# A change to a kernel

A Trainium2 kernel in Tile. Each change is traced through the code before it is run; then its result is given, and at the end why.

## The inputs

From the reference program:

~~~python
D_MODEL = 1024
BATCH = 1
SEQ = 2048
DEPTH = 1
DEC_BATCH = 8
DEC_SEQ = 16
PAST_LEN = 512
CHUNK = 64
M_HEADS = 4
M_HEAD_DIM = 128
M_WIDTH = M_HEADS * M_HEAD_DIM
A_Q_HEADS = 8
A_KV_HEADS = 2
A_HEAD_DIM = 64
A_GROUP = A_Q_HEADS // A_KV_HEADS
A_WIDTH = A_Q_HEADS * A_HEAD_DIM
KV_WIDTH = A_KV_HEADS * A_HEAD_DIM
MIX_WIDTH = M_WIDTH + A_WIDTH
IN_WIDTH = 4 * M_WIDTH + 2 * M_HEADS + A_WIDTH + 2 * KV_WIDTH
WINDOW = 128
WIN_CHUNKS = WINDOW // CHUNK
ROPE_THETA = 10000.0
D_FF = 2816
UP_WIDTH = 2 * D_FF
CONV_W = 3
LN_EPS = 1e-5
DEEPNORM_ALPHA = (2 * DEPTH) ** 0.25
DEEPNORM_BETA = (8 * DEPTH) ** -0.25
kernel_name = 'hybrid_mlstm_swa_convffn_stream_step'
_drawn_inputs = setup_inputs
def setup_inputs(seed: int = 0) -> dict:
    key = jax.random.key(seed)
    ks = jax.random.split(key, 24)
    def nrm(k, shape, scale):
        return jax.random.normal(k, shape, jnp.float32) * scale
    return {
        'x_prompt': nrm(ks[0], (BATCH, SEQ, D_MODEL), 1.0),
        'x_sample': nrm(ks[1], (DEC_BATCH, DEC_SEQ, D_MODEL), 1.0),
        'state_mlstm_C': nrm(ks[2], (DEPTH, DEC_BATCH, M_HEADS, M_HEAD_DIM, M_HEAD_DIM), 0.3),
        'state_mlstm_n': nrm(ks[3], (DEPTH, DEC_BATCH, M_HEADS, M_HEAD_DIM), 0.3),
        'state_mlstm_m': nrm(ks[4], (DEPTH, DEC_BATCH, M_HEADS), 1.0),
        'cache_swa_k': nrm(ks[5], (DEPTH, DEC_BATCH, WINDOW, A_KV_HEADS, A_HEAD_DIM), 1.0),
        'cache_swa_v': nrm(ks[6], (DEPTH, DEC_BATCH, WINDOW, A_KV_HEADS, A_HEAD_DIM), 1.0),
        'state_conv': nrm(ks[7], (DEPTH, DEC_BATCH, CONV_W - 1, UP_WIDTH), 1.0),
        'w_in': nrm(ks[8], (DEPTH, D_MODEL, IN_WIDTH), D_MODEL ** -0.5),
        'b_igate': nrm(ks[9], (DEPTH, M_HEADS), 0.1),
        'b_fgate': jnp.linspace(3.0, 6.0, M_HEADS, dtype=jnp.float32)[None, :] + nrm(ks[10], (DEPTH, M_HEADS), 0.1),
        'g_mlstm_norm': 1.0 + nrm(ks[11], (DEPTH, M_WIDTH), 0.02),
        'attn_sinks': nrm(ks[12], (DEPTH, A_Q_HEADS), 0.5),
        'w_out': nrm(ks[13], (DEPTH, MIX_WIDTH, D_MODEL), MIX_WIDTH ** -0.5 * DEEPNORM_BETA),
        'ln1_g': 1.0 + nrm(ks[14], (DEPTH, D_MODEL), 0.02),
        'ln1_b': nrm(ks[15], (DEPTH, D_MODEL), 0.02),
        'w_up': nrm(ks[16], (DEPTH, D_MODEL, UP_WIDTH), D_MODEL ** -0.5),
        'w_conv': nrm(ks[17], (DEPTH, CONV_W, UP_WIDTH), CONV_W ** -0.5),
        'b_conv': nrm(ks[18], (DEPTH, UP_WIDTH), 0.02),
        'w_down': nrm(ks[19], (DEPTH, D_FF, D_MODEL), D_FF ** -0.5 * DEEPNORM_BETA),
        'ln2_g': 1.0 + nrm(ks[20], (DEPTH, D_MODEL), 0.02),
        'ln2_b': nrm(ks[21], (DEPTH, D_MODEL), 0.02),
    }
def setup_inputs(seed=0):
    import zlib
    import numpy as np
    out = dict(_drawn_inputs(seed))
    spreads = {}
    factors = {'g_mlstm_norm': 21.665,
     'attn_sinks': 200.0,
     'ln1_g': 2.758,
     'ln1_b': 2.75,
     'b_conv': 6.948,
     'ln2_g': 25.864,
     'ln2_b': 24.016,
     'cache_swa_k': 6.852,
     'cache_swa_v': 5.457}
    for name, (base, spread) in spreads.items():
        noise = np.random.default_rng([zlib.crc32(name.encode()), seed]).standard_normal(out[name].shape)
        drawn = base * np.exp(spread * noise) if base else spread * noise
        out[name] = __import__('jax').numpy.asarray(drawn.astype(out[name].dtype))
    for name, factor in factors.items():
        out[name] = (out[name] * factor).astype(out[name].dtype)
    return out
~~~

## The kernel

This version passes the check below. Parts that the changes do not touch are left out, as marked.

~~~python
from contextlib import ExitStack, nullcontext
import numpy as np
import concourse.bass as bass
import concourse.tile as tile
from concourse import mybir
F32 = mybir.dt.float32
F32R = mybir.dt.float32r
AF = mybir.ActivationFunctionType
ALU = mybir.AluOpType
AX = mybir.AxisListType
P = 128
D = 1024
KD = D // P
SEQ = 2048
DB = 8
# ... lines 16 to 19 left out
MH = 4
# ... lines 21 to 24 left out
ALPHA = 2.0 ** 0.25
KSCALE = float(np.float32(128.0 ** -0.5))
# ... lines 27 to 30 left out
WB = 4
# ... lines 32 to 35 left out
HT = 2 * P
# ... lines 37 to 43 left out
DUNITS = [range(k, min(k + 2, NK2)) for k in range(0, NK2, 2)]
def _consts():
# ... lines 46 to 55 left out
    half = 32
    inv = (np.float32(10000.0) ** (-np.arange(half, dtype=np.float32) / np.float32(half))).astype(np.float32)
# ... lines 58 to 60 left out
    c["rope"] = rp.reshape(NT, P, 3, half).transpose(1, 0, 2, 3)
# ... lines 62 to 71 left out
def _layout(i):
# ... lines 73 to 76 left out
    a["xq"] = x[:SEQ].reshape(4, 2, HT, 2, 4, P).transpose(0, 3, 1, 5, 4, 2)
# ... lines 78 to 80 left out
    qk = [np.concatenate([w[:, c:c + HT], w[:, 512 + c:512 + c + HT]], 1) for c in (0, HT)]
    wi = np.stack([*qk, qa, w[:, 1536:2048], w[:, 1024:1536]], 0)
    a["wi"] = wi.reshape(NG, 2, 4, P, 2, HT).transpose(0, 4, 1, 3, 2, 5)
# ... lines 84 to 113 left out
def _results(r):
    C = np.ascontiguousarray
    y = r["y"].reshape(TOK, D)
    cp, cs = r["cn_p"], r["cn_s"]
    return (
        C(y[:SEQ].reshape(1, SEQ, D)), C(y[SEQ:].reshape(DB, DS, D)),
        C(cp[:, :, :128].transpose(1, 0, 2)[None, None]), C(cp[:, :, 128].T[None, None]),
        C(r["m_p"].reshape(1, 1, MH)),
        C(r["kv_p"][:, :128].reshape(1, 1, P, 2, 64)), C(r["kv_p"][:, 128:].reshape(1, 1, P, 2, 64)),
        C(r["conv_p"].transpose(2, 1, 0).reshape(1, 1, 2, 2 * FF)),
        C(cs[:, :, :, :128].transpose(2, 1, 0, 3)[None]), C(cs[:, :, :, 128].transpose(2, 1, 0)[None]),
        C(r["m_s"].T[None]),
        C(r["kv_s"][:, :128].reshape(1, DB, DS, 2, 64)), C(r["kv_s"][:, 128:].reshape(1, DB, DS, 2, 64)),
        C(r["conv_s"].transpose(2, 3, 1, 0).reshape(1, DB, 2, 2 * FF)),
# ... lines 128 to 162 left out
class Prog:
    def __init__(self, tc, a):
        self.tc, self.nc, self.a = tc, tc.nc, a
    def pool(self, name, bufs=1, space=None, **kw):
# ... lines 167 to 171 left out
    def split(self, hi, lo, src):
        nc = self.nc
        nc.scalar.copy(hi, src)
        nc.vector.tensor_sub(lo, src, hi.bitcast(F32))
    def mm3(self, out, ah, al, bh, bl, start, stop):
        mm = self.nc.tensor.matmul
        mm(out, ah, bh, start=start, stop=False)
        mm(out, ah, bl, start=False, stop=False)
        mm(out, al, bh, start=False, stop=stop)
    def run(self):
        PS = bass.MemoryType.PSUM
        nb = len(OBLOCKS)
        with ExitStack() as es:
# ... lines 185 to 188 left out
            self.cp = es.enter_context(self.pool("const"))
            self.dp = es.enter_context(self.pool("dram", space=bass.MemoryType.DRAM))
            es.enter_context(self.tc.manual_schedule(engines={mybir.EngineType.PE}))
            self.setup()
            self.wp = es.enter_context(self.pool("wsb"))
            self.dps = es.enter_context(self.pool("dps", 3, PS))
# ... lines 195 to 223 left out
            for i, _ in enumerate(dense):
                if i >= 8:
                    next(first, None)
                if i == 21:
                    self.f_tokens(0, 1, "t1", "t3", 7, "t2", 6)
# ... lines 229 to 249 left out
    def setup(self):
# ... lines 251 to 258 left out
        self.zws = [[dp.tile([1 if g < KEPT else 2, P, 4, HT], F32, name=f"zws{g}_{i}") for i in range(4)] for g in range(NG)]
# ... lines 260 to 269 left out
    def warm_up(self):
        z = self.wp.tile([P, 512], F32R, name="zero", tag="wlo", bufs=WB)
        raw = self.wp.tile([P, 512], F32, name="zraw", tag="wraw", bufs=4)
# ... lines 273 to 279 left out
    def i_begin(self):
# ... lines 281 to 307 left out
        for i in it:
            if i[0] == "p":
                uq.append(i)
# ... lines 311 to 315 left out
        self.us = self.ur = 0
# ... lines 317 to 324 left out
        self.raws.append([None, False])
    def release(self, n):
        self.halves[1] += n
    def half(self, shape):
        n = self.halves[0]
        self.halves[0] += 1
        if self.extra is not None:
            e = (n - self.extra) % (2 * WB + 2)
            if e < 2:
                return self.wx.tile(shape, F32R, name="w", tag="wex", bufs=2)
        self.turn = 1 - self.turn
        return self.wp.tile(shape, F32R, name="w", tag=("wlo", "whi")[self.turn], bufs=WB)
# ... lines 337 to 339 left out
    def raw_slot(self, shape):
        e = [self.wp.tile(shape, F32, name="wraw", tag="wraw", bufs=4), False]
        self.raws.append(e)
# ... lines 343 to 351 left out
    def next_raw(self):
# ... lines 353 to 363 left out
        if u[0] == "p":
            _, b, g, s = u
            quad = {1: (0, 0), 2: (0, 1), 7: (1, 0), 6: (1, 1), 4: (1, 1)}
            if b == 0:
# ... lines 368 to 373 left out
                if (g, s) == (1, 1):
                    e = self.raw_of[g, quad[s]] = [self.tp.tile([P, 4, HT], F32, name="wraw", tag="qk", bufs=2), False]
# ... lines 376 to 379 left out
                else:
                    e = self.raw_slot([P, 4, HT])
# ... lines 382 to 385 left out
            else:
                self.raw_of[u] = e = self.raw_slot([P, 4, HT])
# ... lines 388 to 400 left out
    def next_split(self):
        V = self.nc.vector
        if self.us >= self.ur:
            return False
        u = self.uq[self.us]
# ... lines 406 to 408 left out
        self.us += 1
        if u[0] == "g":
            e = self.raw_of.pop(u)
            w = self.half([P, 2, 2, 288])[:, :, :, :264]
# ... lines 413 to 417 left out
        hi, lo = [self.half([P, 1152 if at else 1024])[:, at:at + 1024] for _ in range(2)]
# ... lines 419 to 430 left out
    def split_first(self, g, s, hi, lo):
        nc, V = self.nc, self.nc.vector
# ... lines 433 to 451 left out
        if n > 1:
# ... lines 453 to 456 left out
            for h, l, src, k in ((xh, xl, x, 0), (xh, xl, x, 1), (hv, lv, fv, 0), (hv, lv, fv, 1),
                                 (hv, lv, fv, 2), (xh, xl, x, 2), (hv, lv, fv, 3), (xh, xl, x, 3)):
                with self.tc.issue_after(after) if after else nullcontext():
                    after = nc.scalar.copy(h[:, k], src[:, k]).ins
# ... lines 461 to 474 left out
    def x_slot(self, s):
        return [self.xp.tile([P, 4, HT], F32R, name=n, tag=f"{n}{s}", bufs=1) for n in ("oh", "ol")]
    def x_raw(self, q):
        return self.xp.tile([P, 4, HT], F32, name="xr", tag=f"xr{q}", bufs=1)
# ... lines 479 to 482 left out
    def x_steps(self, b, *steps):
        nc, V = self.nc, self.nc.vector
        r = lambda q: self.xr[b, q]
        for s in steps:
            if s == "t3":
                self.spare = False
                self.xt = e = self.raw_slot([P, 4, HT]) if b else [self.tp.tile([P, 4, HT], F32, name="xt", tag="qk", bufs=2), False]
                V.tensor_sub(e[0], r(4), r(2))
            elif s == "t2":
                V.tensor_add(self.xt[0], self.xt[0], r(1))
            elif s == "t4":
                V.tensor_sub(r(4), r(3), self.xt[0])
                self.xt[1] = True
            elif s == "t1":
                V.tensor_sub(r(2), r(2), r(1))
            else:
                x = self.xt[0] if s in (7, 6) else r({1: 1, 2: 3, 3: 4, "b12": 2, 5: 2, 4: 4}[s])
                self.hx[b, s] = h, l = self.x_slot(4 if s == "b12" else s)
                nc.scalar.copy(h, x)
                V.tensor_sub(l, x, h.bitcast(F32))
    def x_single(self, *steps):
        nc, V = self.nc, self.nc.vector
        raw = self.single_raw
        for i in steps:
# ... lines 507 to 510 left out
            nc.scalar.copy(t[:, 0], src)
            V.tensor_sub(t[:, 1], src, t[:, 0].bitcast(F32))
        self.hs[5] = self.hs[1]
    def i_first_weights(self):
        for q in ((0, 0), (1, 0), (1, 1), (0, 1)):
            self.raw_of[0, q] = self.raw_slot([P, 4, HT])
    def i_dense(self):
# ... lines 518 to 525 left out
        for k in (slice(0, 2), slice(2, 4)):
# ... lines 527 to 549 left out
        begin = {("p", 0, 0, 1): ["b12"], ("p", 0, 0, 2): [3], ("p", 0, 1, 1): ["t3", 7],
                 ("t", 0, 0, -1): ["t2", 6], ("t", 0, 2, -1): ["t1", 5, "t4"]}
        self.sb, self.trans = {}, None
        passages = [{1: ["load"], 7: ["t3", 7], 6: ["t2", 6], 3: [3, "t4"], 4: ["b12", "t1"]},
                    {1: ["load"], 6: ["t3"], 7: [7, "t2"], 5: [6], 3: [3, "t4"], 4: ["b12", "t1"]}]
        sums = 0
        after = None
        for item in self.items:
# ... lines 558 to 600 left out
            behind = self.i_after(b, g, s)
# ... lines 602 to 619 left out
            with self.tc.issue_after(behind) if behind and b == 0 else nullcontext():
# ... lines 621 to 632 left out
    def i_product(self, b, g, s):
        mm = self.nc.tensor.matmul
        ps = self.ib[{1: 0, 2: 0, 6: 1, 5: 1, 3: 1, 7: 2, 4: 2}[s]]
# ... lines 636 to 638 left out
        for c, k0 in pairs:
            m = slice(c * P, c * P + P)
            o = ps[:, c * HT:(c + 1) * HT]
            for k in (k0, k0 + 1):
                for i, (w, x) in enumerate(((wh, hh), (wh, hl), (wl, hh))):
                    l, r = (w[:, k, m], x[:, k]) if g < 2 else (x[:, k, m], w[:, k])
                    mm(o, l, r, start=s in (1, 7) and c == k == i == 0, stop=k == 3 and i == 2, skip_group_check=True)
            yield 645
        if b == 0 and s in (1, 2, 5, 4):
            if s == 1:
                self.sb[g] = self.bank([P, 512], "psx")
            o = self.sb[g][:, :HT] if s in (1, 2) else self.sb[g][:, HT:]
            xh, xl = self.hs[s][:, 0], self.hs[s][:, 1]
            for k in range(4):
                for i, (w, x) in enumerate(((wh, xh), (wh, xl), (wl, xh))):
                    mm(o, x[:, k], w[:, k], start=s == 1 and k == i == 0, stop=s in (2, 4) and k == 3 and i == 2, skip_group_check=True)
                if k % 2:
                    yield 645
    def i_direct(self, b, ti, e, ps):
        mm = self.nc.tensor.matmul
        for k in range(KD):
# ... lines 660 to 662 left out
            else:
                s = slice(ti % 2 * P, ti % 2 * P + P)
                xh, xl = [t[:, k % 4, s] for t in self.hx[b, (1, 2, "b12", 3)[ti // 2 * 2 + k // 4]]]
            o = ps[:, :264]
            for i, (x, w) in enumerate(((xh, wh), (xh, wl), (xl, wh))):
                mm(o, x, w, start=k == i == 0, stop=k == KD - 1 and i == 2, skip_group_check=True)
            if k % 2:
                yield 645
    def i_keys(self, b, ti, ps):
# ... lines 672 to 674 left out
        nc.scalar.copy(kv, ps[:, 8:264])
        nc.scalar.copy(self.gates[b][:, ti, :], ps[:, :8])
        self.rope(kv[:, :P], t, 1, nc.vector)
        nc.sync.dma_start(self.zkv[t], kv)
    def i_store(self, b, g, i, j, ev):
        nc = self.nc
        v = ev.rearrange("p (c m) -> p c m", c=2)
        if g < 2:
            f = 4 * i + 2 * g
            nc.sync.dma_start(self.zqk[b][f:f + 2, :, j * HT:(j + 1) * HT].rearrange("f p m -> p f m"), v)
        else:
            z = (self.zqa, self.zog, self.zv)[g - 2]
            for c in range(2):
                nc.sync.dma_start(z[IBLOCKS[b][2 * j + c]][:, i * HT:(i + 1) * HT], v[:, c])
    def i_out(self, b, g, i, j, src):
# ... lines 690 to 694 left out
        elif not i:
            nc.scalar.copy(ev, src)
# ... lines 697 to 699 left out
    def i_after(self, b, g, s):
        nc, V = self.nc, self.nc.vector
        A, B, C = self.ib
        copy = lambda d, x: nc.scalar.activation(d, x, AF.Copy, scale=KSCALE) if g < 2 else nc.scalar.copy(d, x)
        def add(u):
            if g < 2:
                V.scalar_tensor_tensor(u, C, KSCALE, u, op0=ALU.mult, op1=ALU.add)
            else:
                V.tensor_add(u, C, u)
        if s == 1 and g == 0:
            return nc.scalar.copy(B, A).ins
        elif s == 6:
            self.u2 = self.zev()
            copy(self.u2, B)
        elif s == 2:
            self.i_out(b, g, 0, 0, A)
        elif s == 5:
            u4 = self.zev()
            copy(u4, B)
            add(u4)
            self.i_out(b, g, 1, 1, u4)
        elif s == 4:
            add(self.u2)
            self.i_out(b, g, 1, 0, self.u2)
            if b == 0:
                self.i_batch(g)
        elif s == 3:
            self.i_out(b, g, 0, 1, B)
            if g + 1 < NG:
                nc.scalar.copy(B, A)
    def i_batch(self, g):
        nc = self.nc
        ps = self.sb.pop(g)
        t = NPT
        ev = self.zev()
        if g == 2:
            nc.scalar.copy(ev, ps)
# ... lines 737 to 739 left out
        if g < 2:
            nc.scalar.copy(ev[:, :HT], ps[:, :HT])
            nc.scalar.activation(ev[:, HT:], ps[:, HT:], AF.Copy, scale=KSCALE)
# ... lines 743 to 747 left out
        else:
            nc.scalar.copy(ev, ps)
        nc.sync.dma_start((self.zog, self.zv)[g - 3][t], ev)
    def i_transposes(self):
# ... lines 752 to 754 left out
        ps = self.bank([P, 4, P], "pxt")
# ... lines 756 to 758 left out
        nc.scalar.copy(out, ps.rearrange("p a b -> p (a b)"))
        z = self.zqk[0][:, :, 4 * P:]
        for i in range(2):
            nc.sync.dma_start(z[4 * i + 2 * g:4 * i + 2 * g + 2].rearrange("f p m -> p f m"),
                              out[:, i * HT:(i + 1) * HT].rearrange("p (f m) -> p f m", f=2))
    def d_sums(self, k, step):
        nc, V = self.nc, self.nc.vector
# ... lines 766 to 771 left out
        if step == 1:
            l, r = slice(0, 512), slice(512, D)
# ... lines 774 to 780 left out
    def rope(self, A, t, nt, adder):
        V = self.nc.vector
        n = A.shape[-1]
        B = self.mp.tile([P, 512], F32, name="rb", tag="rb", bufs=1)[:, :n]
        r, i0 = self.angles[t]
        cos, ms, sin = [r[:, i0:i0 + nt, i:i + 1, :] for i in range(3)]
        w = A.rearrange("p (t x d) -> p t x d", t=nt, d=32)
        h = lambda z, s: z.rearrange("p (t h s d) -> p t h s d", t=nt, s=2, d=32)[:, :, :, s]
        over = lambda z: z.to_broadcast([P, nt, n // (64 * nt), 32])
        V.tensor_mul(h(B, 0), h(A, 1), over(ms))
        V.tensor_mul(h(B, 1), h(A, 0), over(sin))
        V.tensor_mul(w, w, cos.to_broadcast([P, nt, n // (32 * nt), 32]))
        adder.tensor_add(A, A, B)
# ... lines 794 to 800 left out
    def x_pair(self, b, p):
# ... lines 802 to 811 left out
        nc.scalar.copy(h, raw)
        (nc.gpsimd if b < nb - 1 and p % 2 else nc.vector).tensor_sub(l, raw, h.bitcast(F32))
        self.xs.setdefault(b, []).extend((h[:, i], l[:, i]) for i in range(2))
    def group(self, b, tiles, u0, last):
# ... lines 816 to 820 left out
        for r in rounds:
            ps = {i: self.dps.tile([P, 512], F32, name="dps", tag="dps") for i in r}
            for k in range(KD):
# ... lines 824 to 826 left out
                for i in r:
                    s = slice(i * P, i * P + P)
# ... lines 829 to 837 left out
    def bank(self, shape, name):
        self.chains.ask(HOLDS.get(name, 3500))
        return self.tps.tile(shape, F32, name=name, tag="tb")
    def t_setup(self):
        nc, a, tp = self.nc, self.a, self.tp
        def ld(n):
            t = self.one("k_" + n, list(a[n].shape))
# ... lines 845 to 869 left out
        self.C = self.work("C", [P, MH, 129], bufs=2)
        nc.vector.memset(self.C, 0.0)
# ... lines 872 to 877 left out
    def gate_logs(self, b):
# ... lines 879 to 886 left out
        V = nc.vector
        V.scalar_tensor_tensor(e, x, -1.0, x, op0=ALU.mult, op1=ALU.min)
# ... lines 889 to 894 left out
        for c in (15.0, 13.0, 11.0, 9.0, 7.0, 5.0, 3.0):
            V.scalar_tensor_tensor(p, p, 1.0 / c, s2, op0=ALU.add, op1=ALU.mult)
        V.scalar_tensor_tensor(p, p, 1.0, s, op0=ALU.add, op1=ALU.mult)
        V.tensor_scalar_min(x, x, 0.0)
        V.scalar_tensor_tensor(x, p, -2.0, x, op0=ALU.mult, op1=ALU.add)
# ... lines 900 to 903 left out
        ps = self.bank([MH, 2, P], "pgr")
# ... lines 905 to 911 left out
    def y_row(self, i, b, M):
        self.nc.vector.scalar_tensor_tensor(self.ay[i][32:36], b, -1.0, M, op0=ALU.mult, op1=ALU.subtract)
    def m_cols(self, i, mp=None):
        nc = self.nc
        ps = self.bank([P, 40], "pcol")
# ... lines 917 to 934 left out
    def m_chain(self):
# ... lines 936 to 958 left out
        nc.sync.dma_start(self.a["cn_p"], self.C)
    def m_rows(self, t, b, ti):
        V = self.nc.vector
# ... lines 962 to 964 left out
        V.tensor_tensor_scan(bc, lf, self.seg[:, 0], 0.0, op0=ALU.add, op1=ALU.add)
        V.tensor_sub(a_, li, bc)
        V.tensor_tensor_scan(M, self.seg[:, 0], a_, self.mc, op0=ALU.add, op1=ALU.max)
# ... lines 968 to 987 left out
    def m_masked(self, pm, mask):
        dt = self.work("dt", [P, MH, P])
        self.nc.vector.tensor_tensor(dt, pm, mask.rearrange("p (o m) -> p o m", o=1).to_broadcast([P, MH, P]), op=ALU.add)
# ... lines 991 to 1000 left out
        ps = self.bank([P, MH, P], "pscore")
# ... lines 1002 to 1009 left out
        ps = self.bank([P, MH, P], "pkt")
# ... lines 1011 to 1013 left out
    def m_norm(self, num, emt, og):
        nc = self.nc
        V = nc.vector
        s4 = lambda n: self.work(n, [P, MH], bufs=2)
        st = self.work("bst", [P, MH, 6], bufs=2)
        mv = self.work("bmv", [P, MH, 2], bufs=2)
        r, q, s = s4("mr"), s4("mq"), s4("ms")
        for h in range(MH):
            V.bn_stats(st[:, h], num[h // 2][:, h % 2, :P])
            V.bn_aggr(mv[:, h], st[:, h])
# ... lines 1024 to 1026 left out
        for h in range(MH):
            V.scalar_tensor_tensor(hn[:, h], num[h // 2][:, h % 2, :P], mv[:, h, 0:1], og[:, h], op0=ALU.subtract, op1=ALU.mult)
# ... lines 1029 to 1045 left out
        ps = self.bank([P, MH, P], "pht")
# ... lines 1047 to 1052 left out
    def m_tile(self, t, load, i, mp):
        nc = self.nc
        V = nc.vector
# ... lines 1056 to 1064 left out
        ps = self.m_scores(qk)
# ... lines 1066 to 1072 left out
        for j in range(2):
            ps = self.bank([P, 2, 129], "pnum")
            for i in range(2):
                h = 2 * j + i
                nc.tensor.matmul(ps[:, i], sd[:, h], v1[:, h], start=True, stop=False)
                nc.tensor.matmul(ps[:, i], qk[:, h], self.C[:, h], start=False, stop=True)
            num.append(ps)
        Cn = self.work("C", [P, MH, 129], bufs=2)
        for j in range(2):
# ... lines 1082 to 1085 left out
            for i in range(2):
                h = 2 * j + i
                V.scalar_tensor_tensor(Cn[:, h], self.C[:, h], wi[:, h, P - 1:P], ps[:, i], op0=ALU.mult, op1=ALU.add)
        self.C = Cn
# ... lines 1090 to 1130 left out
    def swa(self, t):
        nc = self.nc
        V = nc.vector
# ... lines 1134 to 1139 left out
        if t == 0:
            slots, nk = [0], 1
            mask = self.mswa[:, :P]
            sel = slice(0, 1)
        else:
            slots, nk = sorted([(t - 1) % RING, r]), 2
            mask = self.mswa[:, P:] if slots[1] == r else self.mswa[:, :2 * P]
            sel = slice(slots[0], slots[1] + 1, slots[1] - slots[0])
        N = nk * P
        mix = self.work("mixa", [P, 4, P])
        def scores(j0):
            sink = [x.rearrange("p (k j) -> p k j", k=2)[:, :, j0:j0 + 2] for x in (self.sink, self.nsink)]
            sc = self.work("sc", [P, 4, 2 * P], bufs=2)
            mx, es, sm = [self.work(n, [P, 4], bufs=2) for n in ("amx", "aes", "asm")]
            ps = [self.bank([P, 2, 2, P], "psc") for _ in range(2)]
            for j in range(2):
                for i, (q, k) in enumerate(((qh, self.kh), (qh, self.kl), (ql, self.kh))):
                    for kvh in range(2):
                        rs = slice(64 * kvh, 64 * kvh + 64)
                        nc.tensor.matmul(ps[kvh][:, j, :nk], q[rs, j0 + j], k[rs, sel], start=i == 0, stop=i == 2)
            for kvh in range(2):
                for j in range(2):
                    c = 2 * kvh + j
                    V.tensor_tensor_reduce(out=sc[:, c, :N], in0=ps[kvh][:, j, :nk].rearrange("p a b -> p (a b)"), in1=mask, scale=1.0, scalar=-3e38,
                                           op0=ALU.add, op1=ALU.max, accum_out=mx[:, c:c + 1])
            w = lambda x: x.rearrange("p (k j) -> p k j", k=2)
            V.scalar_tensor_tensor(w(mx), w(mx), -0.125, sink[1], op0=ALU.mult, op1=ALU.min)
            V.tensor_add(w(es), sink[0], w(mx))
            return sc, mx, es, sm
        def exps(sc, mx, es, sm):
            nc.scalar.activation(es, es, AF.Exp)
            for j in range(4):
                nc.scalar.activation(sc[:, j, :N], sc[:, j, :N], AF.Exp, bias=mx[:, j:j + 1], scale=0.125, accum_out=sm[:, j:j + 1])
        def divided(sc, mx, es, sm):
            V.tensor_add(sm, sm, es)
# ... lines 1175 to 1180 left out
        z.append(scores(2))
# ... lines 1182 to 1191 left out
        for kt in range(nk + 1):
            new = self.work("pth", [P, 2, 512], bufs=2) if kt < nk else None
            for kvh in range(2) if kt < nk else ():
# ... lines 1195 to 1197 left out
                nc.scalar.copy(new[:, kvh], pp)
# ... lines 1199 to 1208 left out
        nc.scalar.copy(mix.rearrange("p a b -> p (a b)"), po)
        self.mix_out(t, 4, mix)
    def t_sample(self):
        nc, a = self.nc, self.a
        V = nc.vector
# ... lines 1214 to 1223 left out
        V.tensor_tensor_scan(bc, self.seg[:, 1], lf, 0.0, op0=ALU.mult, op1=ALU.add)
# ... lines 1225 to 1227 left out
        V.tensor_tensor_scan(M, self.seg[:, 2], ar, 0.0, op0=ALU.add, op1=ALU.max)
# ... lines 1229 to 1265 left out
        def weighted(h):
            vws = []
            for tag, b0 in zip((("qh", "ql", "qa"), ("mixa", "v1", "hn"))[h % 2], (0, 3, 6)):
# ... lines 1269 to 1271 left out
                vws.append((vw, b0, nb))
            return vws
        vws = weighted(0)
        for j in range(2):
            ps = self.bank([P, 2, 129], "pnum")
            for i in range(2):
                h = 2 * j + i
                cn = states[h]
                if h + 2 < MH:
                    states.append(state(h + 2))
# ... lines 1282 to 1285 left out
                for bb in (0, 2, 4, 6, 1, 3, 5, 7):
                    rows = slice(bb // 2 * 32, bb // 2 * 32 + 32)
# ... lines 1288 to 1297 left out
            num.append(ps)
# ... lines 1299 to 1307 left out
    def swa_cache(self, half):
        nc, a = self.nc, self.a
        HB = DB // 2
        bs = slice(half * HB, half * HB + HB)
# ... lines 1312 to 1316 left out
    def swa_sample(self, load, kvc):
        nc, a = self.nc, self.a
        V = nc.vector
# ... lines 1320 to 1329 left out
        HB = DB // 2
        sk = self.sinkx.to_broadcast([P, HB])
        for half in range(2):
            bs = slice(half * HB, half * HB + HB)
            kc, vc = kvc
            vn = self.work("pth", [DS, HB, P], bufs=2, name="vn")
            nc.sync.dma_start(vn, self.zkv[t][half * 64:half * 64 + 64, P:].rearrange("(b l) e -> l b e", b=HB))
            sc = self.work("sc", [P, HB, NK], bufs=2, name="scs")
            mx, es, sm = [self.work(n, [P, HB], bufs=2) for n in ("amx", "aes", "asm")]
            for b0 in (0, 2):
                ps = self.bank([P, 2, NK], "pscs")
                for i in range(2):
                    b = half * HB + b0 + i
                    for kvh in range(2):
                        rs = slice(64 * kvh, 64 * kvh + 64)
# ... lines 1345 to 1348 left out
            V.scalar_tensor_tensor(mx, mx, 0.125, sk, op0=ALU.mult, op1=ALU.max)
            V.tensor_sub(es, sk, mx)
            nc.scalar.activation(es, es, AF.Exp)
# ... lines 1352 to 1354 left out
            V.tensor_add(sm, sm, es)
            V.reciprocal(sm, sm)
            nc.gpsimd.tensor_mul(sc, sc, sm.rearrange("p (b o) -> p b o", o=1).to_broadcast([P, HB, NK]))
            if half:
                self.a_load = self.swa_dma(0)
            yield 2700, 6500
            pts = self.work("pth", [P, 2, HB, P], bufs=2, name="pts")
            pp = self.bank([P, HB, P], "ppt")
            pp2 = self.bank([DS, HB, P], "ppt2")
            for i in range(HB):
                nc.tensor.transpose(pp[:, i], sc[:, i, :P], self.ident)
                nc.tensor.transpose(pp2[:, i], sc[:, i, P:], self.ident)
            nc.scalar.copy(pts[:, 0], pp)
            nc.scalar.copy(pts[:DS, 1], pp2)
            yield 860, 2500
            po = self.bank([P, HB, 64], "ppo")
            halves = [slice(64 * kvh, 64 * kvh + 64) for kvh in range(2)]
            for b in range(HB):
                for cs in halves:
                    nc.tensor.matmul(po[cs, b], vc[:, b, cs], pts[:, 0, b, cs], start=True, stop=False)
                for cs in halves:
                    nc.tensor.matmul(po[cs, b], vn[:, b, cs], pts[:DS, 1, b, cs], start=False, stop=True)
            nc.scalar.copy(mix.rearrange("p j (b l) -> p j b l", b=DB)[:, :, bs], po.rearrange("p b (j l) -> p j b l", j=4))
            if half == 0:
                kvc = self.swa_cache(1)
            yield 1900, 500 if half else 7000
        self.mix_out(t, 4, mix)
    def norm_last(self, y, g, bb, dst, st):
        nc, V = self.nc, self.nc.vector
        mv, s = self.stats(y, st)
        for c in (slice(0, 512), slice(512, 1024)):
            V.scalar_tensor_tensor(y[:, c], y[:, c], mv[:, 0:1], g[:, c], op0=ALU.subtract, op1=ALU.mult)
        for c in (slice(0, 512), slice(512, 1024)):
            V.scalar_tensor_tensor(y[:, c], y[:, c], s[:, 0:1], bb[:, c], op0=ALU.mult, op1=ALU.add)
            nc.sync.dma_start(dst[:, c], y[:, c])
    def stats(self, y, st=None):
        nc = self.nc
        V = nc.vector
        half = st is not None
        if not half:
# ... lines 1395 to 1401 stand in the diff
        nc.gpsimd.tensor_tensor(s[:, 0:1], s[:, 1:2], self.mhalf[:, 0:1], op=ALU.pow)
        return mv, s
    def norm(self, y, g, bb, z):
        V = self.nc.vector
        st = self.wp.tile([P, 2, 6], F32, name="lst", tag="lst", bufs=2)
        V.bn_stats(st[:, 0], y[:, :512])
        yield
        mv, s = self.stats(y, st)
        yield
        V.scalar_tensor_tensor(y, y, mv[:, 0:1], g, op0=ALU.subtract, op1=ALU.mult)
        yield
        V.scalar_tensor_tensor(y, y, s[:, 0:1], bb, op0=ALU.mult, op1=ALU.add)
        self.nc.sync.dma_start(z, y)
    def norm_steps(self, y, g, bb, out):
        nc = self.nc
        V, S = nc.vector, nc.scalar
        one = lambda n, w: self.f2.tile([P, w], F32, name=n, tag=n, bufs=3)
        s = one("nst", 4)
        junk = lambda: self.f2.tile([P, D], F32, name="junk", tag="junk", bufs=1)
        yield
        S.activation(junk(), y, AF.Copy, accum_out=s[:, 0:1])
        yield
        V.tensor_scalar_mul(s[:, 1:2], s[:, 0:1], -1.0 / D)
        yield
        S.activation(junk(), y, AF.Square, bias=s[:, 1:2], accum_out=s[:, 2:3])
        yield
        V.tensor_scalar(s[:, 2:3], s[:, 2:3], 1.0 / D, EPS, op0=ALU.mult, op1=ALU.add)
        nc.gpsimd.tensor_tensor(s[:, 3:4], s[:, 2:3], self.mhalf[:, 0:1], op=ALU.pow)
        yield
        V.scalar_tensor_tensor(y, y, s[:, 1:2], g, op0=ALU.add, op1=ALU.mult)
        yield
        V.scalar_tensor_tensor(y, y, s[:, 3:4], bb, op0=ALU.mult, op1=ALU.add)
        nc.sync.dma_start(out, y)
    def o_setup(self):
        self.ln1, self.norms, self.ynext = [], [], []
        for n in ("ln1_g", "ln1_b"):
            t = self.mp.tile([P, D], F32, name="o_" + n, tag="o_" + n)
            self.nc.sync.dma_start(t, self.a[n].to_broadcast([P, D]))
            self.ln1.append(t)
# ... lines 1441 to 1445 left out
    def o_block(self, b):
        nc, nb = self.nc, len(OBLOCKS)
        tiles = OBLOCKS[b]
        ys = self.ynext + [self.o_x(t) for t in tiles[len(self.ynext):]]
        self.ynext = []
        outs = [self.fp.tile([P, D], F32, name="ymix", tag="hst", bufs=2) for _ in tiles] if b == nb - 1 else ys
        for hf in range(2):
            c = slice(hf * 512, hf * 512 + 512)
            steps = 0
            for cost, ti, ps in self.group(b, tiles, 8 * b + 4 * hf, hf == 1):
# ... lines 1456 to 1467 left out
                nc.vector.scalar_tensor_tensor(y[:, c], ys[ti][:, c], ALPHA, ps, op0=ALU.mult, op1=ALU.add)
                if hf and b < nb - 1:
                    self.norms.append(self.norm(y, *self.ln1, self.zh[tiles[ti]]))
# ... lines 1471 to 1477 left out
    def o_late(self):
        nc, V = self.nc, self.nc.vector
        st = []
        for y, t in self.late:
            st.append(self.stats(y))
            yield
        for hf in range(2):
            c = slice(hf * 512, hf * 512 + 512)
# ... lines 1486 to 1490 left out
            for (y, t), (mv, s) in zip(self.late, st):
                V.scalar_tensor_tensor(y[:, c], y[:, c], mv[:, 0:1], gb[:, 0], op0=ALU.subtract, op1=ALU.mult)
                V.scalar_tensor_tensor(y[:, c], y[:, c], s[:, 0:1], gb[:, 1], op0=ALU.mult, op1=ALU.add)
# ... lines 1494 to 1511 left out
    def f_hT(self, b):
# ... lines 1513 to 1525 left out
        for ti in range(len(tiles)):
            for i in range(2):
# ... lines 1528 to 1530 left out
                nc.scalar.copy(R[:, 4 * i:4 * i + 4, ti * P:(ti + 1) * P], ps)
# ... lines 1532 to 1534 left out
    def f_tokens(self, b, *steps):
        V = self.nc.vector
        R, W = self.hraw[b], len(FBLOCKS[b]) * P
        h = W // 2
        r1, r2, r3, r4 = R[:, :4, :h], R[:, :4, h:W], R[:, 4:, :h], R[:, 4:, h:W]
        src = {1: r1, 7: r2, 6: r2, 2: r3, 5: r1, 3: r4, 4: r3}
        for s in steps:
            if s == "t1":
                V.tensor_sub(r1, r2, r1)
            elif s == "t3":
                V.tensor_sub(r2, r4, r2)
            elif s == "t2":
                V.tensor_sub(r2, r4, r1)
            elif s == "t4":
                V.tensor_sub(r3, r3, r2)
            else:
                pool = self.fp if s in (1, 7, 6) else self.f3 if s == 4 else self.f2
                hi = pool.tile([P, 4, 384], F32R, name=f"hh{s}", tag=f"hh{s}", bufs=1)
                lo = pool.tile([P, 4, 384], F32R, name=f"hl{s}", tag=f"hl{s}", bufs=1)
                self.split(hi[:, :, :h], lo[:, :, :h], src[s])
                self.hc[b, s] = hi[:, :, :h], lo[:, :, :h]
    def f_slot(self, dt=F32R):
        self.slot = (self.slot + 1) % 10
        if self.slot < 8:
            return self.wp.tile([P, KD, P], dt, name="uw", tag=("whi", "wlo")[self.slot % 2], bufs=WB)
        return self.wx.tile([P, KD, P], dt, name="uw", tag="wex", bufs=2)
    def f_raw(self, b, j):
        nc = self.nc
        v, g = [self.wp.tile([P, KD, P], F32, name=n, tag="wraw", bufs=4) for n in ("wv", "wg")]
# ... lines 1564 to 1570 left out
        nc, V = self.nc, self.nc.vector
# ... lines 1572 to 1597 left out
            self.split(w[:, 0], w[:, 1], q)
            if i is not None:
                nc.sync.dma_start(keep, w.bitcast(F32))
        self.wc[b, j, s] = w[:, 0], w[:, 1]
        return True
    def f_ups(self, n):
        nc = self.nc
        for _ in range(AHEAD - n):
            self.f_next()
        self.banks = [[pool.tile([P, 512], F32, name=n, tag=n) for _ in range(3)] for pool, n in ((self.fup, "fup"), (self.dps, "dps"))]
        self.f_written(0)
        self.f_tokens(0, 2)
        late = self.o_late()
        nb = len(FBLOCKS)
        nxt = None
        for i, (b, j, s) in enumerate(self.seq):
            if s == 6 and j == 6 and b + 1 < nb:
                nxt = self.f_hT(b + 1)
            if i == 4:
                self.f_written(1)
            if (b, j, s) == (nb - 2, NFF // 2, 6):
                hist = self.f3.tile([P, 2, 2, NFF, DB, 2], F32, name="hist", tag="hist", bufs=1)
                self.sconv, self.convs = hist[:, 0], hist[:, 1]
                nc.sync.dma_start(self.sconv, self.a["sconv"].rearrange("p (v j) b r -> p v j b r", v=2))
            self.f_product(b, j, s)
            while self.made < min(i + 1 + (AHEAD if b == 0 else AHEAD + 2), len(self.seq)):
                self.f_next()
            self.f_after(b, j, s)
            if i < 4:
                self.f_tokens(0, *((5,), (3,), ("t4",), (4,))[i])
            if j >= 2 and s in (6, 5):
                next(late, None)
            if nxt and s in (6, 5):
                next(nxt, None)
            if b + 1 < nb and j == NFF - 1:
                if s == 1:
# ... lines 1634 to 1648 stand in the diff
    def f_product(self, b, j, s):
        h = len(FBLOCKS[b]) * P // 2
        ps = self.banks[j % 2][{1: 0, 2: 0, 6: 1, 5: 1, 3: 1, 7: 2, 4: 2}[s]][:, :h]
        wh, wl = self.wc.pop((b, j, s))
        hh, hl = self.hc[b, s]
        mm = self.nc.tensor.matmul
        for k in range(4):
            for i, (l, r) in enumerate(((wh, hh), (wh, hl), (wl, hh))):
                mm(ps, l[:, k], r[:, k], start=s in (1, 7) and k == 0 and i == 0, stop=k == 3 and i == 2, skip_group_check=True)
    def f_after(self, b, j, s):
        nc, f2 = self.nc, self.f2
        V, S = nc.vector, nc.scalar
        W = len(FBLOCKS[b]) * P
        h = W // 2
        has_s = NPT in FBLOCKS[b]
# ... lines 1664 to 1671 stand in the diff
        if s == 6:
            u = f2.tile([P, 2, 770], F32, name="u", tag="u", bufs=2)
            self.u = u, *[f2.tile([P, 384], F32, name=m, tag=m, bufs=k)[:, :h] for m, k in (("u2", 2), ("u4", 2))]
            nc.gpsimd.tensor_copy(u[:, :, 0:2], self.prev[:, :, j])
            if has_s:
                nc.gpsimd.tensor_copy(u[:, :, 2 + WP:2 + n].rearrange("p v (b l) -> p v b l", b=DB)[:, :, :, 0:2], self.sconv[:, :, j])
        u, u2, u4 = self.u
        us = u[:, :, 2 + WP:2 + n].rearrange("p v (b l) -> p v b l", b=DB) if has_s else None
# ... lines 1680 to 1700 stand in the diff
            S.activation(c[:, v], u[:, v, 2:2 + n], AF.Identity, bias=w[3], scale=w[2])
            for i in (1, 0):
                V.scalar_tensor_tensor(c[:, v], u[:, v, i:i + n], w[i], c[:, v], op0=ALU.mult, op1=ALU.add)
        nc.gpsimd.tensor_copy(self.prev[:, :, j], u[:, :, WP:WP + 2])
        if has_s:
            nc.gpsimd.tensor_copy(self.convs[:, :, j], us[:, :, :, DS:])
        if b == 0:
            nc.sync.dma_start(self.zc[j], c)
            return
        self.f_gate(c, b, j, WP, n)
        i = (b - 1) * NFF + j
        i = i - 2 if 2 <= i < 20 else i - 6 if 24 <= i < 28 else None
        if b and i is not None:
            W0 = len(FBLOCKS[0]) * P
            c = self.f3.tile([P, 2, 768], F32, name="cc", tag="cc", bufs=2)[:, :, :W0]
            nc.sync.dma_start(c, self.zc[i])
            self.f_gate(c, 0, i, W0, W0)
    def f_gate(self, c, b, j, WP, n):
        nc, V = self.nc, self.nc.vector
        W = len(FBLOCKS[b]) * P
        th = self.f3.tile([P, 768], F32, name="th", tag="th", bufs=2)[:, :n]
        nc.scalar.activation(th, c[:, 1], AF.Tanh, scale=0.5)
        V.scalar_tensor_tensor(th, th, 1.0, c[:, 1], op0=ALU.add, op1=ALU.mult)
        V.tensor_mul(th, th, c[:, 0])
        nc.sync.dma_start(self.zf[b][j, :, :WP], th[:, :WP])
        if n > WP:
            nc.sync.dma_start(self.zf[b][j, :, WP:].rearrange("p (b l) -> p b l", b=DB),
                              th[:, WP:].rearrange("p (b l) -> p b l", b=DB)[:, :, 2:])
    def d_begin(self):
        nb = len(FBLOCKS)
        self.dseq = [(b, s, u) for b in range(nb) for s in (DLAST if b == nb - 1 else DORDER) for u in range(len(DUNITS))]
        self.dw, self.df, self.dr, self.in_down = {}, {}, {}, False
        self.nw = self.nt = self.ring = 0
        self.dq = {}
        nu = len(DUNITS)
        for u in range(nu):
            self.d_load(0, 1, u)
            for b in range(nb):
                n = 7 * nu * b + u
                for q, at in ((1, n - 2 * nu + 4), (2, n - nu + 4), (3, n + 4), (4, n + 4)):
                    if b or q > 2:
                        self.dq.setdefault(at, []).append((b, q, u))
# ... lines 1743 to 1745 left out
    def d_load(self, b, q, u):
# ... lines 1747 to 1753 left out
        ks = slice(DUNITS[u][0], DUNITS[u][-1] + 1)
# ... lines 1755 to 1758 left out
    def d_weights(self):
        if self.nw >= len(self.dseq):
            return
        b, s, u = self.dseq[self.nw]
        self.nw += 1
        ks = DUNITS[u]
        m, k0, c0 = {1: (None, 0, 0), 2: (None, NK2, 0), 3: (None, NK2, 512), 5: (0, 0, 0), 7: (0, 0, 512), 4: (1, 0, 0), 6: (1, 0, 512)}[s]
        src = self.a["wdn"] if m is None else self.zt[m]
        src = src[k0 + ks[0]:k0 + ks[-1] + 1, :, c0:c0 + 512].rearrange("k p n -> p k n")
        n = len(ks) * 512
        raw = self.wp.tile([P, 1024], F32, name="wraw", tag="wraw", bufs=4)
        hi, lo = [self.f_slot().rearrange("p a b -> p (a b)") for _ in range(2)]
        v = lambda t: t[:, :n].rearrange("p (a b) -> p a b", b=512)
        self.nc.sync.dma_start(v(raw), src)
        self.split(hi[:, :n], lo[:, :n], raw[:, :n])
        self.dw[b, s, u] = v(hi), v(lo)
    def d_tokens(self):
        if self.nt >= len(self.dseq):
            return
        V = self.nc.vector
        b, s, u = self.dseq[self.nt]
        self.nt += 1
        h, one = self.d_shape(b)
        ks = slice(DUNITS[u][0], DUNITS[u][-1] + 1)
        n = len(DUNITS[u])
        r = {q: self.dr[b, q][:, ks, :h] for q in (1, 2, 3, 4) if (b, q) in self.dr}
        w = self.fp.tile([P, 2, 2, 384], F32R, name="fu", tag=("hh1", "hl1", "hh7", "hl7", "hh6", "hl6")[self.ring % 6], bufs=1)
        self.ring += 1
        if s == 6:
            V.tensor_sub(r[1], r[4], r[1])
        q = {1: 1, 4: 4, 6: 1, 2: 2, 5: 4, 7: 3, 3: 2}[s]
        wide = h + one if s in (1, 2, 3) else h
        self.split(w[:, 0, :n, :wide], w[:, 1, :n, :wide], self.dr[b, q][:, ks, :wide])
        if s == 5 and one:
            self.split(w[:, 0, :n, h:h + one], w[:, 1, :n, h:h + one], self.dr[b, 1][:, ks, h:h + one])
        if s == 4:
            V.tensor_add(r[4], r[3], r[4])
            V.tensor_sub(r[3], r[1], r[3])
        if s == 5:
            V.tensor_sub(r[2], r[2], r[1])
        self.df[b, s, u] = w[:, 0], w[:, 1]
        for l in self.dq.pop(self.nt, ()) if self.in_down else ():
            self.d_load(*l)
    def f_downs(self):
        nc, a, f2 = self.nc, self.a, self.f2
        V, S = nc.vector, nc.scalar
        mm = nc.tensor.matmul
        ln2 = []
        for n in ("ln2_g", "ln2_b"):
            t = self.fp.tile([P, D], F32, name="f_" + n, tag="hst", bufs=2)
            nc.sync.dma_start(t, a[n].to_broadcast([P, D]))
            ln2.append(t)
        self.skew(self.fp, 480)
        self.in_down = True
        for u in range(len(DUNITS)):
            self.d_load(0, 2, u)
        for n in sorted(n for n in self.dq if n <= self.nt):
            for l in self.dq.pop(n):
                self.d_load(*l)
        x = [self.fup.tile([P, 512], F32, name="fht", tag="fht", bufs=2) for _ in range(2)]
        banks = self.banks[0] + self.banks[1] + x
        for bank in x:
            for i in range(4):
                mm(bank[:, i * P:(i + 1) * P], self.ident, self.ident, start=i == 0, stop=i == 3, skip_group_check=True)
        role = {1: (0, 1, 2), 2: (0, 1, 2), 4: (3, 5, 0), 7: (3, 5, 2), 6: (6, 7, 4), 5: (6, 7, 4), 3: (6, 7, 4)}
# ... lines 1824 to 1839 stand in the diff
            ta, tb = (tiles[2 * np_], None) if p == np_ else (tiles[p], tiles[np_ + p])
            if s == 1:
                S.copy(banks[role[6][2 if p == np_ else p]], ps)
# ... lines 1843 to 1849 stand in the diff
                add(tb, 1, ps, True)
            elif s == 7:
                add(tb, 0, ps, False)
                add(tb, 1, ps, False)
                pending.append(finish(tb, b, s))
            elif s == 3:
                add(ta, 1, ps, True)
                pending.append(finish(ta, b, s))
        def add(t, half, ps, first):
            y = ys[t][:, half * 512:half * 512 + 512]
            if first:
                V.scalar_tensor_tensor(y, y, ALPHA, ps, op0=ALU.mult, op1=ALU.add)
            else:
# ... lines 1863 to 1869 stand in the diff
        for g, (b, s, u) in enumerate(self.dseq):
            tiles = FBLOCKS[b]
            h, one = self.d_shape(b)
            np_ = h // P
            ts = [*tiles[:np_], *tiles[2 * np_:]] if s == 1 else tiles[np_:2 * np_] if s == 2 else []
            if 0 <= u - 2 < len(ts):
                t = ts[u - 2]
                ys[t] = f2.tile([P, D], F32, name="yacc", tag="yacc", bufs=6)
                nc.sync.dma_start(ys[t], self.zh[t])
            ops[u] = *self.dw.pop((b, s, u)), *self.df.pop((b, s, u))
            cols = [*range(np_), *([np_] if one and s in (1, 2, 5, 3) else [])]
            last = b == nb - 1 and s == DLAST[-1]
            if not last:
                for p in cols[::-1] if s == 7 else cols:
                    product(s, p, [u])
            elif u == 0:
                cols = cols[::-1]
                for p in cols:
# ... lines 1888 to 1898 stand in the diff
            for f in pending[:2] * (2 if b == nb - 1 and s == DLAST[-1] else 1):
                if next(f, self) is self and f in pending:
                    pending.remove(f)
            while self.nw < min(g + 5, len(self.dseq)):
                self.d_weights()
            while self.nt < min(g + 6, len(self.dseq)):
                self.d_tokens()
def kernel(**inputs):
    import concourse.bacc as bacc
    from concourse.bass_utils import run_bass_kernel_spmd
    arrays = _layout(inputs)
    nc = bacc.Bacc("TRN2", target_bir_lowering=False, num_devices=1, dynamic_dma_scratch_size=2048)
    args = {n: nc.dram_tensor(n, v.shape, F32, kind="ExternalInput").ap() for n, v in arrays.items()}
    for n, s in OUTS.items():
        args[n] = nc.dram_tensor(n, s, F32, kind="ExternalOutput").ap()
    with tile.TileContext(nc) as tc:
        Prog(tc, args).run()
    r = run_bass_kernel_spmd(nc, [arrays], core_ids=[0])
    return _results(r.results[0])
~~~

## The check

Each version is built for the chip and then run in the instruction-level simulator with its race detector on. The run must end, and the outputs must be finite and agree with the reference within bounds. A version can fail by a data race, a semaphore race, a deadlock, NaN or inf, wrong values, a read of memory that it has not written, or a refusal by the build. The simulator fills memory that was never written with NaN and refuses most reads of bytes that still belong to an earlier tile. Tile gives a tile its slot at its first write; tiles of one tag take their slots in the order in which the code first writes them, while other ready work may be reordered; a deadlock over slots is found when the kernel is built. The race detector takes semaphore waits and drains, with what follows from them, as order. Queue order serves between TensorE's matmuls and transposes, except in the row-tile case below; on another engine it does not order a compute instruction's write after an earlier compute instruction's read, whatever the distance. It also counts as data races, when nothing orders them, two engines on one PSUM bank and 32-partition quadrant, reads included; two matmuls from different row tiles of one tiling mode into one bank and quadrant; and two Pool instructions in which different Q7 cores both read or both write the same 16 partitions, the cores being counted from each operand's start partition. A wait on an engine's compute instruction covers its earlier compute instructions. Most reads of SBUF or PSUM bytes last written under another tensor's name are refused, padding included.

## Change 1, to the kernel above

~~~diff
--- before.py
+++ after.py
@@ -1395,7 +1395,7 @@
             st = self.wp.tile([P, 2, 6], F32, name="lst", tag="lst", bufs=2)
         mv = self.wp.tile([P, 2], F32, name="lmv", tag="lmv", bufs=2)
         s = self.wp.tile([P, 2], F32, name="lsc", tag="lsc", bufs=2)
-        for i in range(half, 2):
+        for i in range(0 if half else 2):
             V.bn_stats(st[:, i], y[:, i * 512:(i + 1) * 512])
         V.bn_aggr(mv, st)
         V.tensor_scalar_add(s[:, 1:2], mv[:, 1:2], EPS)
@@ -1634,15 +1634,22 @@
                     for _ in nxt:
                         pass
                     nxt = None
-                self.f_tokens(b + 1, *{1: (1, "t1", "t3"), 7: (7, "t2"), 6: (6,), 2: (2,), 5: (5, "t4"), 3: (3,), 4: (4,)}[s])
+                with self.behind():
+                    self.f_tokens(b + 1, *{1: (1, "t1", "t3"), 7: (7, "t2"), 6: (6,), 2: (2,), 5: (5, "t4"), 3: (3,), 4: (4,)}[s])
             if b == nb - 1 and j == NFF - 3 and s == 6:
                 self.d_begin()
             if b == nb - 1 and j == NFF - 1 and s not in (1, 7):
-                self.d_weights()
-                if s != 4:
-                    self.d_tokens()
+                with self.behind():
+                    self.d_weights()
+                    if s != 4:
+                        self.d_tokens()
         nc.sync.dma_start(self.a["conv_p"], self.prev.rearrange("p v j r -> p (v j) r"))
         nc.sync.dma_start(self.a["conv_s"], self.convs.rearrange("p v j b r -> p (v j) b r"))
+    def behind(self):
+        es = ExitStack()
+        for i in self.gone:
+            es.enter_context(self.tc.issue_after(i.ins))
+        return es
     def f_written(self, i):
         for c in range(4):
             self.nc.tensor.matmul(self.banks[i][1][:, c * P:(c + 1) * P], self.ident, self.ident, start=c == 0, stop=c == 3, skip_group_check=True)
@@ -1664,8 +1671,10 @@
         WP = W - P if has_s else W
         n = WP + (DB * (DS + 2) if has_s else 0)
         A, B, C = [x[:, :h] for x in self.banks[j % 2]]
+        self.gone = []
+        gone = self.gone.append
         if s == 1:
-            S.copy(B, A)
+            gone(S.copy(B, A))
             return
         if s == 7:
             return
@@ -1680,21 +1689,21 @@
         m = WP - h
         dec = lambda z: z[:, m:].rearrange("p (b l) -> p b l", b=DB)
         if s == 6:
-            S.copy(u2, B)
+            gone(S.copy(u2, B))
         elif s == 2:
-            S.copy(u[:, 0, 2:2 + h], A)
+            gone(S.copy(u[:, 0, 2:2 + h], A))
         elif s == 5:
-            S.copy(u4, B)
-            V.tensor_add(u[:, 1, 2 + h:2 + WP], C[:, :m], u4[:, :m])
+            gone(S.copy(u4, B))
+            gone(V.tensor_add(u[:, 1, 2 + h:2 + WP], C[:, :m], u4[:, :m]))
             if has_s:
-                V.tensor_add(us[:, 1, :, 2:], dec(C), dec(u4))
+                gone(V.tensor_add(us[:, 1, :, 2:], dec(C), dec(u4)))
         elif s == 3:
-            S.copy(u[:, 0, 2 + h:2 + WP], B[:, :m])
+            gone(S.copy(u[:, 0, 2 + h:2 + WP], B[:, :m]))
             if has_s:
-                S.copy(us[:, 0, :, 2:], dec(B))
+                gone(S.copy(us[:, 0, :, 2:], dec(B)))
         if s != 4:
             return
-        V.tensor_add(u[:, 1, 2:2 + h], C, u2)
+        gone(V.tensor_add(u[:, 1, 2:2 + h], C, u2))
         c = self.f3.tile([P, 2, 768], F32, name="cc", tag="cc", bufs=2)[:, :, :n]
         for v in range(2):
             w = [self.cw[:, v * NFF + j, i:i + 1] for i in range(4)]
@@ -1824,16 +1833,16 @@
         nb, nu = len(FBLOCKS), len(DUNITS)
         ys, ops = {}, {}
         last_tile = FBLOCKS[-1][0]
-        st = self.wp.tile([P, 2, 6], F32, name="st", tag="st", bufs=1)
-        def product(s, p, units):
-            ps = banks[role[s][2 if p == np_ else p]]
+        st = self.wp.tile([P, 4, 6], F32, name="st", tag="st", bufs=1)
+        def product(s, p, units, q=slice(0, 512)):
+            ps = banks[role[s][2 if p == np_ else p]][:, q]
             c = slice(p * P, p * P + P)
             for u in units:
                 wh, wl, fh, fl = ops[u]
                 n = len(DUNITS[u])
                 for k in range(n):
                     for i, (l, r) in enumerate(((fh, wh), (fh, wl), (fl, wh))):
-                        mm(ps, l[:, k, c], r[:, k], start=s in (1, 4, 7) and u == 0 and k == 0 and i == 0,
+                        mm(ps, l[:, k, c], r[:, k, q], start=s in (1, 4, 7) and u == 0 and k == 0 and i == 0,
                            stop=u == nu - 1 and k == n - 1 and i == 2, skip_group_check=True)
         def after(s, p):
             ps = banks[role[s][2 if p == np_ else p]]
@@ -1843,7 +1852,8 @@
             elif s == 2:
                 add(ta, 0, ps, True)
                 if ta == last_tile:
-                    V.bn_stats(st[:, 0], ys[ta][:, :512])
+                    for i in range(2):
+                        V.bn_stats(st[:, i], ys[ta][:, i * HT:i * HT + HT])
             elif s in (4, 6):
                 add(tb, 0, ps, s == 4)
             elif s == 5 and tb is not None:
@@ -1863,7 +1873,7 @@
                 V.tensor_add(y, y, ps)
         def finish(t, b, step):
             if b == nb - 1 and step == 3:
-                self.norm_last(ys[t], *ln2, a["y"][t], st if t == last_tile else None)
+                self.norm_last(ys[t], *ln2, a["y"][t], None)
                 return
             yield from self.norm_steps(ys[t], *ln2, a["y"][t])
         pending = []
@@ -1888,11 +1898,19 @@
                     product(s, p, [u])
             elif u == nu - 1:
                 cols = cols[::-1]
-                for p in cols:
+                for p in cols[:-1]:
                     product(s, p, range(1, nu))
                     after(s, p)
                     for _ in pending.pop():
                         pass
+                y = ys[last_tile]
+                for i in range(2):
+                    q = slice(i * HT, i * HT + HT)
+                    product(s, cols[-1], range(1, nu), q)
+                    z = y[:, 512:][:, q]
+                    V.scalar_tensor_tensor(z, z, ALPHA, banks[role[s][cols[-1]]][:, q], op0=ALU.mult, op1=ALU.add)
+                    V.bn_stats(st[:, 2 + i], z)
+                self.norm_last(y, *ln2, a["y"][last_tile], st)
             if u == nu - 1 and not last:
                 for p in cols[::-1] if s == 7 else cols:
                     after(s, p)
~~~

### Trace

1. The hunks, in order.
- `stats`: `range(half, 2)` becomes `range(0 if half else 2)`; touches `st`, `y`, `V.bn_aggr(mv, st)`.
- `f_ups`: `f_tokens(b + 1, ...)`, `d_weights()`, `d_tokens()` go inside `with self.behind():`.
- New `behind`: one `tc.issue_after(i.ins)` per entry of `self.gone`.
- `f_after`: `self.gone` is reset per call and collects the copies and adds that read banks `A`, `B`, `C`.
- `f_downs`: `st` grows from `[P, 2, 6]` to `[P, 4, 6]`; `product` takes a column slice `q` of the bank and of `r`.
- `after`, `s == 2`: one 512-wide `bn_stats` becomes two of width `HT` = 256 into `st[:, 0]`, `st[:, 1]`.
- `finish`: `norm_last` always gets `None`.
- Last step: loop over `cols[:-1]`; the remaining column runs as two 256-wide halves, filling `st[:, 2 + i]`, then `norm_last(..., st)`.

2. The callers of `stats`, with `half = st is not None`.
- `norm_last` with `None`, and `o_late` with `self.stats(y)`: `half` is False. Before, `range(False, 2)` gave i = 0, 1; now `range(2)` gives i = 0, 1. Both rows of the fresh `lst` tile are written before `bn_aggr`.
- `norm_last` with the 4-row `st`: `half` is True, `range(0)` is empty; the caller has to fill all four rows (step 4).
- `norm`: it allocates `st = self.wp.tile([P, 2, 6], F32, name="lst", tag="lst", bufs=2)`, writes `V.bn_stats(st[:, 0], y[:, :512])`, yields, then calls `mv, s = self.stats(y, st)`. The diff does not touch `norm`.

3. Does anything write `st[:, 1]` on the path through `norm`? Before the change `range(True, 2)` gave i = 1, so `V.bn_stats(st[:, 1], y[:, 512:1024])` ran inside `stats`. After it `0 if half else 2` is 0 and the loop body never runs. `V.bn_aggr(mv, st)` reads all 12 floats per partition, bytes 0 to 47 of the tile; only bytes 0 to 23 are written under this tile. Between the allocation and the call `norm` has one `bn_stats` and one `yield`, and `st` is local to the generator, so no other writer exists.

Is `norm` reached? `o_block` has `if hf and b < nb - 1: self.norms.append(self.norm(y, *self.ln1, self.zh[tiles[ti]]))`. The definition of `OBLOCKS` and the lines that advance `self.norms` are left out. The printed branches on `b < nb - 1` and `b == nb - 1`, and the store `self.nc.sync.dma_start(z, y)` into `self.zh[...]`, which `f_downs` reads with `dma_start(ys[t], self.zh[t])`, show that `norm` is the layer-norm path of the earlier blocks.

What do bytes 24 to 47 hold? Tag `lst` has `bufs=2`. The printed users of the tag are `norm`, then `stats` through `o_late` (advanced in `f_ups`) and `norm_last` (in `f_downs`). The first `norm` tile takes one slot, the second the other, the third returns to the first. On each trip row 0 alone is written, so row 1 of the slot has either never been written or holds bytes of a tile that lay at that address earlier. The read by `bn_aggr` on the first trip is thus a read of bytes that this tile never wrote, on every schedule. Were the read let through with NaN fill, `mv`, `s` and `y` would carry NaN into `zh`; the check lists a read of unwritten memory as its own failure, and that read comes earlier than any use of `mv`.

4. The 4-row `st` in `f_downs`. Rows 0, 1 are written when `s == 2` and `ta == last_tile`, from columns 0:256 and 256:512, after `add(ta, 0, ps, True)`. Rows 2, 3 are written in the new tail from `z = y[:, 512:][:, q]`, columns 512:768 and 768:1024. Is the tail's column the one of `last_tile`? After `cols = cols[::-1]` the last entry is p = 0, and `ta = tiles[p]` = `FBLOCKS[-1][0]` = `last_tile`. All four rows are written before `bn_aggr(mv, st)`, each over 256 elements. The tile is 96 bytes per partition against 48 before. `DLAST` is left out; `finish` tests `step == 3` for the last block.

5. The reversal of `cols`. `cols` is rebuilt on each trip of `for g, (b, s, u) in enumerate(self.dseq)`, so the reversal at u = 0 and the one at u = nu − 1 each start from the forward list. With `np_` = 2 and `one`, the list is [2, 1, 0]; `cols[:-1]` is [2, 1], each followed by `after(s, p)` and `pending.pop()`, which takes the `finish` that `after` just appended for s = 3. The tail appends nothing. `banks[role[s][cols[-1]]]` is `role[3][0]` = bank index 6, the same as `product` picks for p = 0.

6. Accumulation in the split bank. For s = 3 `start=s in (1, 4, 7) and ...` is False on every matmul, so no bits are cleared. The Trainium skill, "PSUM — Partial Sum Buffer", states that a matmul without the first flag adds where the bit is set, and that the bits go per column. The u = 0 product wrote columns 0:512 with the default `q`, so all bits are set; the halves add to 0:256 and 256:512. `r[:, k, q]` is `[128, 256]` and matches `ps[:, q]`; the stationary `l[:, k, c]` is unchanged.

7. Is the vector read of half 0 a bank conflict with the matmuls of half 1? The same skill page counts disjoint columns of one bank and quadrant as a collision. Both accesses go to one PSUM tile, where Tile serialises same-bank pairs of two engines: the i = 0 `scalar_tensor_tensor` waits for its matmuls, the i = 1 matmuls wait for that read. The instruction has one PSUM input and a float scalar `ALPHA`, which is legal on VectorE.

8. `behind`. `self.f_after(b, j, s)` runs before either use in the same trip, so `self.gone` exists; for s = 7 it is empty and the stack holds nothing. Each edge points from a later-traced instruction to an earlier one on the same engine. Could an edge close a cycle over slots? The instructions in `gone` write `B`, `u`, `u2`, `u4` and read banks filled by `f_product`, whose operands `hc[b, s]` and `wc` were traced earlier. The wrapped splits write `hh{s}`/`hl{s}`, `whi`/`wlo`/`wex` and `wraw` slots, released by matmuls that precede them in the code. The added order is the code order, and in it these slots come free before the splits that take them, so it adds no cycle. `.ins` is read from scalar copies in `i_after` already; here it is also read from vector adds, whose return value the printed lines do not otherwise use.

9. Weighing. The rewrite of the tail holds together: its riskiest access, the read of bank 6 between two matmul groups, is ordered as in step 7. The fault of step 3 is certain on every schedule: the loop change suits the new four-row caller but leaves `norm` with one row of two, and the first `V.bn_aggr(mv, st)` in the output-projection phase reads `st[:, 1]` unwritten. It is met before any `f_ups` or `f_downs` code runs. A build refusal from `behind` is possible but not shown by any line. The forecast is a failure on a read of unwritten or stale memory, with NaN as the second reading.

Verdict before the run: it reads memory that it has not written, or goes out of bounds (chance of passing: 2 in 100).

### Result

The version read memory that it had not written, or went out of bounds.

~~~text
RuntimeError: Attempt to read data for sbuf tensor lst_9357 (id: 1189) accessed memory that's partially uninitialized
~~~

## Trying a fix

Step 3 found this fault. The message's `lst_9357` is an `lst` tile allocated in `norm`, and "partially uninitialized" is its row 1 at `V.bn_aggr(mv, st)`; id 1189 only identifies the tensor. `norm` has to fill that row, since `stats` must leave the tail's four-row tile alone.

~~~diff
--- before.py
+++ after.py
@@ -1407,4 +1407,5 @@
         V.bn_stats(st[:, 0], y[:, :512])
         yield
+        V.bn_stats(st[:, 1], y[:, 512:])
         mv, s = self.stats(y, st)
         yield
~~~

Both rows of each `norm` tile are now written before `bn_aggr`, with the second `bn_stats` in the same generator step where `stats` issued it before the change, so no tile or slot is added. The calls with `None` and the four-row call stay complete. What remains is code that the first failure hid: the edges from `behind` and the split bank in the tail. The build accepted the edges and the bank accesses share one tile, so a pass is likely. Chance of passing: 88 in 100.

The patched version passed the check.

The patched version passed in the simulator; it was not run on a chip. The added `bn_stats` restores the missing write, so it cures the fault and keeps `behind` and the split tail, which no run tested alone. It gives up nothing printed, and no other printed caller of `stats` lacks a row. "`norm` has to fill that row" is too strong: `stats` could also fill it, for two-row tiles alone.

## Why change 1 failed

The rule comes from the code and the message: every row that `bn_aggr` reads needs a writer under that tile.

The result would be wrong on a chip too: by the code, mean and variance would combine columns 0:512 with stale bytes in place of columns 512:1024 (not run).

The trace in hindsight. Step 3 decided it, and it holds. One detail of step 8 is false: in `d_weights` the `wraw` tile is written by `dma_start(v(raw), src)` and read by the split, so that split does not write it and no matmul releases it; the verdict did not rest on this. Step 3 rested on left-out lines for `norm` being reached; the message settles that, and settles the unwritten read against the NaN reading of step 9. Steps 4 and 5 rested on the left-out `DLAST`, `FBLOCKS` and `d_shape`; `np_` = 2 was an assumed value. Step 8 rested on unseen allocations and on `.ins` of vector adds; the build went through, which closes both doubts and the refusal that step 9 held possible. The patched version keeps `behind` and the split tail and passes, which agrees with the conclusions of steps 4 to 8 in the simulator without testing each alone.

To carry over. When a loop bound in a shared helper such as `stats` is changed to suit one caller's new tile shape, list every caller and count, for each, the rows written by caller and helper together against the rows that the aggregate reads.
